# A change to a kernel

A Trainium2 kernel in raw Bass. Each change is traced through the code before it is run; then its result is given, and at the end why.

## The inputs

From the reference program:

~~~python
D_MODEL = 1024
BATCH = 1
SEQ = 512
DEPTH = 2
DEC_BATCH = 8
DEC_SEQ = 1
PAST_LEN = 256
PAGE_SIZE = 128
N_PAGES = PAST_LEN // PAGE_SIZE
HEAD_DIM = 64
W_A = D_MODEL // 2
W_B = D_MODEL - W_A
H_A = W_A // HEAD_DIM
H_B = W_B // HEAD_DIM
H_IDX = 4
D_IDX = 64
TOPK_MAX = 256
D_FF = 4 * D_MODEL
ROPE_THETA = 10000.0
EPS = 1e-6
Q_BLOCK = 128
RET_CHUNK = 128
COL_SIZES = (W_A, W_A, W_A, H_IDX * D_IDX, D_IDX, H_IDX, W_B, W_B, W_B, W_B)
N_IN = sum(COL_SIZES)
kernel_name = "hymba_dsa_retention_decoder_step"
F32 = jnp.float32
_drawn_inputs = setup_inputs
def setup_inputs(seed: int = 0) -> dict:
    key = jax.random.key(seed)
    ks = jax.random.split(key, 20)
    used = DEC_BATCH * N_PAGES
    n_pool = used + max(1, used // 4)
    nrm = jax.random.normal
    def gain(k, shape):
        return 1.0 + 0.05 * nrm(k, shape, F32)
    page_table = jax.random.permutation(ks[0], n_pool)[:used].reshape(DEC_BATCH, N_PAGES).astype(jnp.int32)
    return {
        "x_prompt": nrm(ks[1], (BATCH, SEQ, D_MODEL), F32),
        "x_sample": nrm(ks[2], (DEC_BATCH, DEC_SEQ, D_MODEL), F32),
        "cache_k": nrm(ks[3], (DEPTH, n_pool, PAGE_SIZE, H_A, HEAD_DIM), F32),
        "cache_v": nrm(ks[4], (DEPTH, n_pool, PAGE_SIZE, H_A, HEAD_DIM), F32),
        "cache_kidx": nrm(ks[5], (DEPTH, n_pool, PAGE_SIZE, D_IDX), F32),
        "state_ret": nrm(ks[6], (DEPTH, DEC_BATCH, H_B, HEAD_DIM, HEAD_DIM), F32),
        "page_table": page_table,
        "w_in": nrm(ks[7], (DEPTH, D_MODEL, N_IN), F32) * D_MODEL ** -0.5,
        "w_out": nrm(ks[8], (DEPTH, D_MODEL, D_MODEL), F32) * D_MODEL ** -0.5,
        "g_ret": gain(ks[9], (DEPTH, W_B)),
        "g_mix_pre": gain(ks[10], (DEPTH, D_MODEL)),
        "g_mix_post": gain(ks[11], (DEPTH, D_MODEL)),
        "g_ffn_pre": gain(ks[12], (DEPTH, D_MODEL)),
        "g_ffn_post": gain(ks[13], (DEPTH, D_MODEL)),
        "w_up": nrm(ks[14], (DEPTH, D_MODEL, D_FF), F32) * D_MODEL ** -0.5,
        "w_down": nrm(ks[15], (DEPTH, D_FF, D_MODEL), F32) * D_FF ** -0.5,
    }
def setup_inputs(seed=0):
    import zlib
    import numpy as np
    out = dict(_drawn_inputs(seed))
    spreads = {}
    factors = {}
    for name, (base, spread) in spreads.items():
        noise = np.random.default_rng([zlib.crc32(name.encode()), seed]).standard_normal(out[name].shape)
        drawn = base * np.exp(spread * noise) if base else spread * noise
        out[name] = __import__('jax').numpy.asarray(drawn.astype(out[name].dtype))
    for name, factor in factors.items():
        out[name] = (out[name] * factor).astype(out[name].dtype)
    return out
~~~

## The kernel

This version passes the check below. Parts that the changes do not touch are left out, as marked.

~~~python
import numpy as np
import concourse.bass as bass
from concourse import mybir
from contextlib import ExitStack
F32 = mybir.dt.float32
I32 = mybir.dt.int32
ALU = mybir.AluOpType
ACT = mybir.ActivationFunctionType
AX_X = mybir.AxisListType.X
D = 1024
DEPTH = 2
SEQ = 512
NB = 8
PAGE = 128
NPAGES = 2
PAST = PAGE * NPAGES
L = PAST + 1
HD = 64
NH = 8
NI = 4
FF = 4 * D
P = 128
KD = D // P
TOK = SEQ + NB
HALVES = (slice(0, SEQ // 2), slice(SEQ // 2, TOK))
WIDE = TOK - SEQ // 2
NT = SEQ // P
TILES = NT + 1
TOPK_P = min(256, SEQ // 4)
TOPK_S = min(256, L // 4)
W = 512
# ... lines 32 to 34 left out
UNIT = 2048
SLOTS = 4
U_PROJ, U_OUT, U_HALF, U_UP = 16, 4, 4, 8
U_FFN = U_PROJ + U_OUT + U_HALF
UNITS = U_FFN + 4 * U_UP
# ... lines 40 to 46 stand in the diff
CSLOTS = 4
EPS = 1e-6
# ... lines 49 to 62 left out
def parts_of(c):
    return len(BLOCKS) if c in BLOCKED else TILES
def done_base(c):
    return sum(parts_of(m) for m in range(c))
def read_base(c):
    return sum(1 if m in BLOCKED else TILES for m in range(c))
# ... lines 69 to 74 stand in the diff
    if c in BLOCKED:
        return 8 if BLOCKS[i] else 4
# ... lines 77 to 120 left out
BANKS = [dict(X=EARLY_X[q], **{r: EARLY_BANKS[(3 * q + i) % 8] for i, r in enumerate("YWZ")}) for q in range(EARLY)]
# ... lines 122 to 145 left out
def down_ready(q, which):
    p = STAGES[q][2]
    if p < 2:
# ... lines 149 to 158 stand in the diff
    ssc_read=1, sbias_ready=1, smx_ready=2, sp_ready=2, om_ready=2, att_read=32, p_ready=32, gate_ready=5,
    kbd_ready=4, attm_ready=8, sbd_ready=4, qtd_ready=3, o_read=5, gvar_ready=5, b_ready=5, sret_ready=1, sopart=1,
    rstd_ready=6, x_ready=32, hn_ready=16, ht_ready=16, u2_ready=24, u3_ready=24, c22_ready=24, c21_ready=24,
    c12_ready=24, ft_ready=64, c11_dve=4, dn_ready=16, knew_done=8, gain_ready=5, osq_ready=5,
    pads_ready=2, sq_used=54, s_ready=96, kidx_in=256, gains_in=32, state_in=16, out_ki=32, out_k=32, out_v=32,
# ... lines 164 to 179 left out
    def up(sem):
        n[sem.num] = n.get(sem.num, 0) + 1
        return n[sem.num]
    return n, up
def build(nc, x, w_idx, w_all, gains, g_first, g_ret, cache_k, cache_v, cache_ki, state, pages, tab_cos, tab_sin,
# ... lines 185 to 187 left out
    with ctx:
# ... lines 189 to 191 left out
        h_feat = sb("h_feat", [P, KD, TOK])
# ... lines 193 to 196 left out
        arena = sb("arena", [P, BIG + CSLOTS * 4 * L + 3 * W + 256 + 384 + 512])
# ... lines 198 to 210 left out
        zr = [part(TILES * W, n=W) for _ in range(2)]
        v_tok = part(TILES * W, n=W)
        gate = part(TILES * W, n=W)
        qT = part(4 * SEQ, n=SEQ)
        kbd = part(NT * W, n=W)
        mix_flat = mix.rearrange("p j n -> p (j n)")
# ... lines 217 to 226 left out
        top8 = sb("top8", [P, 8])
# ... lines 228 to 237 left out
        gate_flat = gate.rearrange("p t n -> p (t n)")
        mix_high = mix[:, 4:8, :].rearrange("p j n -> p (j n)")
        kbd_flat = kbd.rearrange("p t n -> p (t n)")
        def quarter(a, at):
# ... lines 242 to 248 stand in the diff
        s_tmp = s_sb[0][:, 0:4 * HD].rearrange("p (h d) -> p h d", d=HD)
        neg_mx = sb("neg_mx", [P, 2])
        rsum = sb("rsum", [P, P_SLOTS]); rinv = sb("rinv", [P, 2])
        gn_mu = sb("gn_mu", [P, TILES, NH]); gn_var = sb("gn_var", [P, TILES, NH])
# ... lines 253 to 267 left out
        qs = sb("qs", [P, NB, P]); kTs = sb("kTs", [P, 4, NB])
# ... lines 269 to 271 left out
        last_in1 = quarter(caches, 3072)
# ... lines 273 to 286 left out
        ps = ctx.enter_context(nc.psum_tensor("ps", [P, 8, 512], F32))
        per_layer = {}
        def sem(name):
            s = ctx.enter_context(nc.semaphore(name))
            if name in PER_LAYER:
                per_layer[s.num] = PER_LAYER[name]
            return s
# ... lines 294 to 300 left out
        first_h = sem("first_h")
# ... lines 302 to 311 left out
        stat_mm = sem("stat_mm")
        std_ready = sem("std_ready")
        rstd_ready = sem("rstd_ready")
        tok_mm = sem("tok_mm")
        tok_std = sem("tok_std")
        rtok_ready = sem("rtok_ready")
        h_ready = sem("h_ready")
        proj_done = sem("proj_done")
        proj_read = sem("proj_read")
        proj_p1 = sem("proj_p1")
        proj_c11 = sem("proj_c11")
        proj_p5 = sem("proj_p5")
        proj_u2 = sem("proj_u2")
        proj_u3 = sem("proj_u3")
        proj_c22 = sem("proj_c22")
        proj_c12 = sem("proj_c12")
# ... lines 328 to 334 stand in the diff
        tr_read = sem("tr_read")
        ts_mm = sem("ts_mm")
        ts_read = sem("ts_read")
        dot_mm = sem("dot_mm")
        dot_read = sem("dot_read")
        comb_done = sem("comb_done")
        sdot_mm = sem("sdot_mm")
        srelu_done = sem("srelu_done")
        wx_ready = sem("wx_ready")
        wm_mm = sem("wm_mm")
        wm_ready = sem("wm_ready")
        ssc_mm = sem("ssc_mm")
# ... lines 347 to 350 left out
        cache_used = sem("cache_used")
# ... lines 352 to 369 left out
        sig_ready = sem("sig_ready")
# ... lines 371 to 391 left out
        st_mm = sem("st_mm")
# ... lines 393 to 411 left out
        out_ki = sem("out_ki")
# ... lines 413 to 416 left out
        act_step = sem("act_step")
# ... lines 418 to 431 left out
        now = [0]
# ... lines 433 to 437 left out
        def bank_taken(c, i):
# ... lines 439 to 441 left out
            if n < TILES + 2:
                return proj_read, 2
            return block_read(c, i - 2) if i >= 2 else block_read(c - 1, parts_of(c - 1) + i - 2)
        def chunk_block(c, which):
            a, b = int(which[0]) - 1, int(which[1]) - 1
# ... lines 447 to 453 stand in the diff
        def product_bank(c, n):
            return ps[:, bank_of(c, BLOCKS.index(n)), 0:W].rearrange("p (t n) -> p t n", t=2)
        def product_at(c, n):
            return done_base(c) + BLOCKS.index(n) + 1
        def past(s):
            return now[0] * per_layer.get(s.num, 0)
# ... lines 460 to 581 left out
        def _(pe):
# ... lines 583 to 632 left out
            def project(c, between):
                width = W if c else W_IDX
                for i, t in enumerate(tile_order(c)):
# ... lines 636 to 645 left out
                    for k in range(KD):
# ... lines 647 to 650 left out
                        if t < NT:
# ... lines 652 to 654 left out
                            if half_here:
                                if k == KD - 1:
                                    last.then_inc(proj_done, 1)
# ... lines 658 to 662 left out
                            between(i, k)
# ... lines 664 to 673 stand in the diff
                    if i < 2:
                        unit_here(2 * c + i)
                    taken, value = bank_taken(c, i)
# ... lines 677 to 692 stand in the diff
                        if n == 0:
# ... lines 694 to 702 stand in the diff
                            between(i, k)
                    last.then_inc(proj_done, 1)
                    between(i, KD - 1)
            def transpose_group(z, c0, c1):
                g = counts.get(tr_mm.num, 0) - past(tr_mm)
                if g >= 2:
                    pe.wait_ge(tr_read, past(tr_read) + g - 1)
# ... lines 710 to 713 left out
            def transpose_sample(z, cols):
                for i, (c0, c1) in enumerate(cols):
                    last = nc.tensor.transpose(ps[0:c1 - c0, 7, i * NB:(i + 1) * NB], z[0:NB, NT, c0:c1], idn[0:NB, 0:NB])
                last.then_inc(ts_mm, 1)
            pairs = [(i * P, (i + 1) * P) for i in range(4)]
            heads = [(i * HD, (i + 1) * HD) for i in range(NI + 1)]
            def beside_idx(i, k):
                if now[0]:
                    if (i, k) == (0, 3):
                        last_stats(now[0] - 1)
                    if (i, k) == (1, KD - 1):
                        pe.wait_ge(sq_used, past(sq_used) - PER_LAYER["sq_used"] + square_number(now[0] - 1, 5, 0, KD - 1)[1])
                        token_sums(0)
                    if (i, k) == (2, KD - 1):
# ... lines 728 to 734 stand in the diff
                    pe.wait_ge(rope_done, past(rope_done) + TILES)
# ... lines 736 to 744 stand in the diff
                    else:
                        pe.wait_ge(dot_read, past(dot_read) + j)
                    for e in range(2):
# ... lines 748 to 756 stand in the diff
                    last.then_inc(sdot_mm, 1)
            def beside_k(i, k):
                if (i, k) == (0, 3):
# ... lines 760 to 762 left out
                    last.then_inc(wm_mm, 1)
                if (i, k) == (0, KD - 1):
                    pe.wait_ge(wm_ready, past(wm_ready) + 1)
                    pe.wait_ge(srelu_done, past(srelu_done) + 1)
                    for g in range(2):
                        last = mm(ps[0:NB, 6, P:P + L], wm[:, g, :], rs[:, g, :], start=(g == 0), stop=(g == 1))
                    last.then_inc(ssc_mm, 1)
                if (i, k) == (1, KD - 1):
                    pe.wait_ge(rope_done, past(rope_done) + 2 * TILES)
# ... lines 772 to 778 stand in the diff
                if (i, k) == (2, 1):
                    pe.wait_ge(rope_done, past(rope_done) + 3 * TILES)
                    pe.wait_ge(ts_read, past(ts_read) + 2)
                    transpose_group(zr[0], *pairs[0])
# ... lines 783 to 984 left out
            def product(q, n):
# ... lines 986 to 1012 left out
                last.then_inc(st_mm, 1)
            for l in range(DEPTH):
                now[0] = l
# ... lines 1016 to 1022 stand in the diff
                project_blocks(5, beside_kb)
                project_blocks(6, lambda i, k: beside_heads(6, i, k))
                project(7, beside_vb)
                for n in range(2 * KD):
                    if n == 0:
                        pe.wait_ge(as_read, past(as_read) + 1)
                        pe.wait_ge(bt_read, past(bt_read) + 2)
                        pe.wait_ge(proj_read, past(proj_read) + read_base(CHUNKS))
# ... lines 1031 to 1066 left out
        def _(act):
# ... lines 1068 to 1088 left out
            def square(norm, h, k, src):
# ... lines 1090 to 1096 left out
                else:
                    if added >= 3:
                        act.wait_ge(sq_used, past(sq_used) + added - 2)
                    dst = sqr[added % 2][:, 0:span(h)]
# ... lines 1101 to 1129 left out
            def evacuate(c, i):
                t = NT if c in BLOCKED else tile_order(c)[i]
                r = rows(t)
                if (c, i) in ((0, 0), (0, 2)):
                    act.wait_ge(rtok_ready, past(rtok_ready) + (2 if i else 1))
                act.wait_ge(proj_done, past(proj_done) + done_base(c) + i + 1)
                if c in (3, 7):
                    dst, sc = v_tok[0:r, t, :], 0
# ... lines 1138 to 1146 stand in the diff
                    rr, end = slice(32 * g, 32 * g + r), (W if c else W_IDX - NI)
                    if c1 > end:
                        nc.scalar.activation(wi[0:r, t, :], ps[rr, bank_of(c, i), end - c0:c1 - c0], ACT.Copy,
                                             scale=rtok[rr, 2, t:t + 1]).then_inc(act_step, 1)
                        act.wait_ge(act_step, up(act_step))
                        c1 = end
                    done = proj_read if g == len(pieces) - 1 else act_step
                    nc.scalar.activation(dst[:, c0:c1], ps[rr, bank_of(c, i), 0:c1 - c0], ACT.Copy,
                                         scale=rtok[rr, sc, t:t + 1]).then_inc(done, 1)
                    act.wait_ge(done, up(done))
# ... lines 1157 to 1163 left out
            def take_p1(c):
                if c == 5:
                    act.wait_ge(out_k, past(out_k) + 32)
                act.wait_ge(proj_done, past(proj_done) + product_at(c, 1))
                nc.scalar.activation(quad_of(c, "21"), product_bank(c, 1), ACT.Copy).then_inc(proj_p1, 1)
                act.wait_ge(proj_p1, up(proj_p1))
            def take_p5(c):
                act.wait_ge(proj_done, past(proj_done) + product_at(c, 5))
                nc.scalar.activation(quad_of(c, "22"), product_bank(c, 5), ACT.Copy).then_inc(proj_p5, 1)
                act.wait_ge(proj_p5, up(proj_p5))
# ... lines 1174 to 1181 left out
            def take_first(c):
                act.wait_ge(proj_done, past(proj_done) + product_at(c, 2))
                scaled(c, "11", product_bank(c, 2), proj_c11)
            def scale_quad(c, which, summed):
                act.wait_ge(summed, past(summed) + BLOCKED.index(c) + 1)
                scaled(c, which, quad_of(c, which), proj_scaled)
# ... lines 1188 to 1278 left out
            def take_c11(q):
                m, h = quad(q, "11")
                act.wait_ge(st_mm, past(st_mm) + product_number(q, 2))
                src = ps[:, BANKS[q]["X"], 0:SEQ // 2]
# ... lines 1283 to 1299 left out
            def final_square(q, which):
                m, h = quad(q, which)
                act.wait_ge(dn_ready, past(dn_ready) + down_ready(q, which))
                square(4, h, m, osb[:, m, HALVES[h]])
            for l in range(DEPTH):
                now[0] = l
                if l == 0:
                    token_roots(0)
                    token_roots(1)
                    for i in range(2):
# ... lines 1310 to 1324 stand in the diff
                    if j >= 2:
# ... lines 1326 to 1349 stand in the diff
                evacuate(3, 1)
                take_groups([kT[:, 0, :], kT[:, 1, :]])
                act.wait_ge(ts_mm, past(ts_mm) + 3)
                nc.scalar.activation(kTs[:], ps[:, 7, 0:4 * NB].rearrange("p (h b) -> p h b", b=NB), ACT.Copy).then_inc(ts_read, 1)
                act.wait_ge(ts_read, up(ts_read))
                take_groups([kT[:, 2, :], kT[:, 3, :]])
                act.dma_start(k_out[bass.ds(l, 1)].rearrange("a (t p) n -> p (a t) n", p=P), zr[0][:, 0:NT, :]).then_inc(out_k, 16)
                act.dma_start(ks_out[bass.ds(l, 1)].rearrange("a p n -> (a p) n"), zr[0][0:NB, NT, :]).then_inc(out_k, 16)
# ... lines 1358 to 1540 left out
        def _(dve):
# ... lines 1542 to 1562 left out
            def rope(c, i):
                nh = NH if c else NI + 1
                t, r = i, rows(i)
                if c in BLOCKED:
                    if t < NT:
                        dve.wait_ge(proj_scaled, past(proj_scaled) + 3 * BLOCKED.index(c) + (3 if t < 2 else 2))
                    else:
                        dve.wait_ge(proj_read, past(proj_read) + read_base(c) + 1)
                    z = tokens_of(c)
                    src = z[0:r, t, :]
# ... lines 1573 to 1579 stand in the diff
                cs = cosT[0:r, t:t + 1, :].to_broadcast([r, nh, HD])
                sn = sinT[0:r, t:t + 1, :].to_broadcast([r, nh, HD])
                v.tensor_tensor(t2[:, :, 0:32], a[:, :, 32:64], sn[:, :, 0:32], ALU.mult).then_inc(dve_step, 1)
                dve.wait_ge(dve_step, up(dve_step))
                v.tensor_tensor(t2[:, :, 32:64], a[:, :, 0:32], sn[:, :, 32:64], ALU.mult).then_inc(dve_step, 1)
                dve.wait_ge(dve_step, up(dve_step))
                v.tensor_tensor(zt.rearrange("p (h d) -> p h d", d=HD), a, cs, ALU.mult).then_inc(dve_step, 1)
                dve.wait_ge(dve_step, up(dve_step))
                v.tensor_tensor(zt, zt, rope_tmp[0:r, 0:nh * HD], ALU.add).then_inc(rope_done, 1)
                dve.wait_ge(rope_done, up(rope_done))
            def chunk_u2(c):
                dve.wait_ge(proj_p1, past(proj_p1) + BLOCKED.index(c) + 1)
                dve.wait_ge(proj_done, past(proj_done) + product_at(c, 6))
                v.tensor_tensor(quad_of(c, "12"), product_bank(c, 6), quad_of(c, "21"), ALU.add).then_inc(proj_u2, 1)
                dve.wait_ge(proj_u2, up(proj_u2))
            def chunk_u3(c):
                dve.wait_ge(proj_done, past(proj_done) + product_at(c, 7))
                v.tensor_tensor(quad_of(c, "21"), product_bank(c, 7), quad_of(c, "21"), ALU.add).then_inc(proj_u3, 1)
                dve.wait_ge(proj_u3, up(proj_u3))
            def chunk_c22(c):
                dve.wait_ge(proj_p5, past(proj_p5) + BLOCKED.index(c) + 1)
                v.tensor_tensor(quad_of(c, "22"), quad_of(c, "22"), quad_of(c, "21"), ALU.add).then_inc(proj_c22, 1)
                dve.wait_ge(proj_c22, up(proj_c22))
            def chunk_c12(c):
                dve.wait_ge(proj_done, past(proj_done) + product_at(c, 3))
                v.tensor_tensor(quad_of(c, "12"), product_bank(c, 3), quad_of(c, "12"), ALU.add).then_inc(proj_c12, 1)
                dve.wait_ge(proj_c12, up(proj_c12))
            def chunk_c21(c):
                dve.wait_ge(proj_done, past(proj_done) + product_at(c, 4))
                v.tensor_tensor(quad_of(c, "21"), quad_of(c, "21"), product_bank(c, 4), ALU.subtract).then_inc(proj_c21, 1)
                dve.wait_ge(proj_c21, up(proj_c21))
            def combine(j):
                b, h = 1 + j // NI, j % NI
                dve.wait_ge(dot_read, past(dot_read) + j + 1)
                r = s_sb[j % 2][:, 0:(b + 1) * P]
                if h == 0:
                    v.tensor_scalar(sc[b], r, wi[:, b, 0:1], None, ALU.mult).then_inc(comb_done, 1)
                    dve.wait_ge(comb_done, up(comb_done))
                else:
                    v.scalar_tensor_tensor(sc[b], r, wi[:, b, h:h + 1], sc[b], ALU.mult, ALU.add).then_inc(comb_done, 1)
                    dve.wait_ge(comb_done, up(comb_done))
                if h == NI - 1:
                    v.tensor_tensor(sc[b][:, b * P:(b + 1) * P], sc[b][:, b * P:(b + 1) * P], causal_bias[:], ALU.add).then_inc(dve_step, 1)
                    dve.wait_ge(dve_step, up(dve_step))
            def select_top(w, t8, rounds):
                for _ in range(rounds):
                    v.max(t8, w).then_inc(dve_step, 1)
                    dve.wait_ge(dve_step, up(dve_step))
                    v.match_replace(w, t8, w, MARK).then_inc(dve_step, 1)
                    dve.wait_ge(dve_step, up(dve_step))
            def block_mask(b):
                v.tensor_scalar(sc[b], sc[b], MARK, NEG, ALU.not_equal, ALU.mult).then_inc(bias_ready, 1)
                dve.wait_ge(bias_ready, up(bias_ready))
# ... lines 1633 to 1819 left out
                v.tensor_tensor(o, o if adds_up(q) else u3s[q % 2], ps[:, BANKS[q]["W"], 0:WIDE], ALU.add).then_inc(c22_ready, 1)
# ... lines 1821 to 1829 left out
                v.tensor_tensor(o, o if adds_up(q) else u2s[q % 2], ps[:, BANKS[q]["W"], 0:WIDE], ALU.add).then_inc(c12_ready, 1)
# ... lines 1831 to 1854 left out
            def ahead(c, i):
                if i == 7:
                    chunk_c12(c)
                if i == 0:
                    chunk_c21(c - 1)
                if i == 4:
                    chunk_u2(c)
# ... lines 1862 to 1883 stand in the diff
                if (c, i, s) == (4, 6, 1):
                    own_values(1)
# ... lines 1886 to 1892 stand in the diff
                if (c, i, s) == (6, 6, 0):
                    decayed_keys(2)
                if (c, i, s) == (6, 6, 1):
                    decayed_keys(3)
# ... lines 1897 to 1903 stand in the diff
                rope(0, 0)
                rope(0, 1)
# ... lines 1906 to 1911 left out
                wv = wi[0:NB, NT:TILES, :]
                v.tensor_tensor(wx[:].rearrange("b g (q h) -> b (g q) h", h=32)[:, :, 0:NI],
# ... lines 1914 to 1926 stand in the diff
                rope(2, 0)
                select_top(sc[1], top8[:], TOPK_P // 8 - 6)
                block_mask(1)
                rope(2, 1)
                dve.wait_ge(ssc_mm, past(ssc_mm) + 1)
# ... lines 1932 to 1936 left out
                rope(2, 2)
                select_top(sc[2], top8[:], 3)
                rope(2, 3)
                select_top(sc[2], top8[:], 3)
# ... lines 1941 to 1947 stand in the diff
                    dve.wait_ge(dve_step, up(dve_step))
                    v.tensor_scalar(nms[:, g:g + 1], mxs[:, g:g + 1], -ATT_SCALE, None, ALU.mult).then_inc(smx_ready, 1)
                    dve.wait_ge(smx_ready, up(smx_ready))
                select_top(sc[3], top8[:], 2)
                for g in range(2):
# ... lines 1953 to 1955 left out
                    v.tensor_scalar(ps_s[:, g, :], ps_s[:, g, :], ris[:, g:g + 1], None, ALU.mult).then_inc(sp_ready, 1)
# ... lines 1957 to 1964 stand in the diff
                rope(4, NT)
# ... lines 1966 to 2073 left out
        def _(pool):
# ... lines 2075 to 2092 left out
            def sum_pair(q, n):
# ... lines 2094 to 2099 left out
                if n == 4 and q >= EARLY:
                    pool.wait_ge(st_mm, past(st_mm) + product_number(q, 2))
                a11, a12, a21, a22 = (block_at(q, which) for which in ("11", "12", "21", "22"))
                s1, s2 = sums_at(q, 1), sums_at(q, 2)
                dst, in0, in1, op = {1: (s1, a21, a22, ALU.add), 2: (s2, s1, a11, ALU.subtract),
                                     3: (a21, a11, a21, ALU.subtract), 4: (a12, a12, s2, ALU.subtract)}[n]
                nc.gpsimd.tensor_tensor(dst, in0, in1, op).then_inc(s_ready, 1)
# ... lines 2107 to 2135 stand in the diff
                    pool.wait_ge(proj_done, past(proj_done) + product_at(c, 0))
# ... lines 2137 to 2144 stand in the diff
            def weight_sums(q):
                sum_pair(q, 1)
# ... lines 2147 to 2150 left out
            for l in range(DEPTH):
                now[0] = l
                pool.wait_ge(ts_read, past(ts_read) + 3)
                for b in range(NB):
                    if b >= CSLOTS:
                        pool.wait_ge(cache_used, past(cache_used) + b - CSLOTS + 1)
                    kc = cring[b % CSLOTS][:].rearrange("p (h k) -> p h k", k=L)
# ... lines 2158 to 2165 stand in the diff
                chunk_sum(4, 3)
                chunk_sum(4, 4)
# ... lines 2168 to 2295 left out
~~~

## The check

Each version is built for the chip and then run in the instruction-level simulator with its race detector on. The run must end, and the outputs must be finite and agree with the reference within bounds. A version can fail by a data race, a semaphore race, a deadlock, NaN or inf, wrong values, a read of memory that it has not written, or a refusal by the build. The simulator fills memory that was never written with NaN and refuses most reads of bytes that still belong to an earlier tile.

## Change 1, to the kernel above

~~~diff
--- before.py
+++ after.py
@@ -40,7 +40,7 @@
 CHUNKS = 8
 CONSTS = 10
 FT = 16
-BLOCKED = (4, 5, 6)
+BLOCKED = (1, 4, 5, 6)
 BLOCKS = (1, 0, 2, 6, 5, 7, 3, 4)
 ATT_STEPS = NT * NH + 4
 P_SLOTS = 4
@@ -69,6 +69,7 @@
 def bank_of(c, i):
     n = done_base(c) + i
     return (0, 1, 2, 3, 5)[n] if n < TILES else n % 2
+DOTS = [(3, 2), (4, 0), (4, 6), (5, 4), (6, 2), (7, 0)]
 ATT_BLOCKS = [(4, 6), (4, 7)] + [(5, i) for i in range(len(BLOCKS))] + [(6, i) for i in range(len(BLOCKS))]
 GATE_ORDER = [NT, 2, 3, 0, 1]
 def block_cost(c, i):
@@ -149,10 +150,10 @@
         return 4 * p + ("11", "22", "21", "12").index(which) + 1
     return 9 + ("11", "21", "22", "12").index(which) // 2 * 4 + {"11": 2 * p - 4, "21": 2 * p - 3, "22": p - 2, "12": p}[which]
 PER_LAYER = dict(
-    proj_done=49, tok_mm=2, tr_mm=19, ts_mm=3, dot_mm=12, sdot_mm=1, wm_mm=1, ssc_mm=1, cache_used=16,
+    proj_done=52, tok_mm=2, tr_mm=19, ts_mm=3, dot_mm=12, sdot_mm=1, wm_mm=1, ssc_mm=1, cache_used=16,
     vrep_mm=1, spt_mm=1, att_mm=32, pt_mm=32, pv_mm=32, as_mm=1, ra_mm=8, su_mm=4, o_mm=4, bt_mm=5, mt_done=16,
-    stat_mm=6, st_mm=168, tok_std=6, proj_read=28, proj_p1=3, proj_c11=3, proj_p5=3, proj_u2=3, proj_u3=3, proj_c22=3, proj_c12=3,
-    proj_c21=3, proj_scaled=9, in_sums=20, chunk_sums=32, gate_sums=4, sig_ready=5, tr_read=19, ts_read=3, dot_read=12, srelu_done=1,
+    stat_mm=6, st_mm=168, tok_std=6, proj_read=24, proj_p1=4, proj_c11=4, proj_p5=4, proj_u2=4, proj_u3=4, proj_c22=4, proj_c12=4,
+    proj_c21=4, proj_scaled=12, first_sums=4, in_sums=12, chunk_sums=32, block_sums=8, sig_ready=5, tr_read=19, ts_read=3, dot_read=12, srelu_done=1,
     wm_ready=1, sp_exp=2, vrep_ready=2, spt_ready=1, p_exp=32, pt_ready=32, as_read=1, blk_read=4,
     gstd_ready=5, bt_read=5, sq_ready=64, wo_read=16, std_ready=6, h_ready=32, p1_ready=24, c11_act=20, f11_ready=16,
     f22_ready=16, f21_ready=16, f12_ready=16, rtok_ready=2, rope_done=25, wx_ready=1, comb_done=12, bias_ready=3,
@@ -242,7 +243,8 @@
             return a[:, at:at + 4 * 2 * P].rearrange("p (k n) -> p k n", n=2 * P)
         in1, in2, in3, in4 = quarter(gate_flat, 3 * W), quarter(mix_high, 0), quarter(mix_high, 2 * W), quarter(temps, 0)
         gate_tmp = [mix_high[:, t * W:(t + 1) * W] for t in range(NT)]
-        cs1, cs2 = quarter(kbd_flat, 0), quarter(kbd_flat, 2 * W)
+        first_in1, first_in4 = quarter(mix_flat, 0), quarter(mix_flat, 2 * W)
+        first_cs, cs = [[quarter(a, 2 * i * W) for i in range(2)] for a in (qT.rearrange("p h n -> p (h n)"), kbd_flat)]
         raw = [temps[:, i * W:(i + 1) * W] for i in range(3)]
         rt = p_sb
         s_bd = sb("s_bd", [P, 4, P])
@@ -328,7 +330,8 @@
         proj_c21 = sem("proj_c21")
         proj_scaled = sem("proj_scaled")
         in_sums = sem("in_sums")
-        gate_sums = sem("gate_sums")
+        block_sums = sem("block_sums")
+        first_sums = sem("first_sums")
         chunk_sums = sem("chunk_sums")
         rope_done = sem("rope_done")
         tr_mm = sem("tr_mm")
@@ -447,7 +450,9 @@
             v = wring[(2 * c + b) % SLOTS][:].rearrange("p (k n) -> p k n", n=W)
             return v[:, :, a * 2 * P:(a + 1) * 2 * P]
         def tokens_of(c):
-            return {4: zr[1], 5: zr[0], 6: gate}[c]
+            return {1: zr[1], 4: zr[1], 5: zr[0], 6: gate}[c]
+        def sums_of_chunk(c):
+            return first_cs if c == 1 else cs
         def quad_of(c, which):
             a, b = int(which[0]) - 1, int(which[1]) - 1
             return tokens_of(c)[:, 2 * b:2 * b + 2, a * 2 * P:(a + 1) * 2 * P]
@@ -664,10 +669,10 @@
                     last.then_inc(proj_done, 1)
                     between(i, KD - 1)
             def sums_here(c, n):
-                if c == 6:
-                    pe.wait_ge(gate_sums, past(gate_sums) + n)
+                if c in (1, 6):
+                    pe.wait_ge(block_sums, past(block_sums) + (4 if c == 6 else 0) + n)
                 else:
-                    pe.wait_ge(chunk_sums, past(chunk_sums) + 4 * (4 * BLOCKED.index(c) + n))
+                    pe.wait_ge(chunk_sums, past(chunk_sums) + 4 * (4 * (c - 4) + n))
             def project_blocks(c, between):
                 q = BLOCKED.index(c)
                 for i, n in enumerate(BLOCKS):
@@ -677,16 +682,20 @@
                     pe.wait_ge(taken, past(taken) + value)
                     if n == 6:
                         sums_here(c, 2)
-                        pe.wait_ge(in_sums, past(in_sums) + 4 * 2)
-                    if n == 5 and c == 6:
-                        pe.wait_ge(in_sums, past(in_sums) + 4 * 5)
+                        pe.wait_ge(first_sums, past(first_sums) + 2)
+                    if n == 5 and c == 1:
+                        pe.wait_ge(first_sums, past(first_sums) + 1)
+                    if n == 5 and c > 1:
+                        pe.wait_ge(in_sums, past(in_sums) + 4 * (3 if c == 6 else 1))
                     if n == 7:
                         sums_here(c, 3)
-                        pe.wait_ge(in_sums, past(in_sums) + 4 * 3)
+                        pe.wait_ge(first_sums, past(first_sums) + 3)
                     if n == 3:
                         sums_here(c, 4)
-                    if n == 4:
-                        pe.wait_ge(in_sums, past(in_sums) + 4 * 4)
+                    if n == 4 and c == 1:
+                        pe.wait_ge(first_sums, past(first_sums) + 4)
+                    if n == 4 and c > 1:
+                        pe.wait_ge(in_sums, past(in_sums) + 4 * 2)
                     for k in range(KD):
                         t, j = divmod(k, 4)
                         low, high = slice(t * P, (t + 1) * P), slice((t + 2) * P, (t + 3) * P)
@@ -694,9 +703,9 @@
                             last = sample_tile(c, i, k)
                         else:
                             a = {1: chunk_block(c, "11"), 2: chunk_block(c, "12"), 3: chunk_block(c, "12"),
-                                 4: chunk_block(c, "22"), 5: cs1, 6: cs2, 7: chunk_block(c, "21")}[n][:, j, :]
-                            b = {1: h_feat[:, j, low], 2: h_feat[:, 4 + j, low], 3: h_feat[:, 4 + j, high], 4: in4[:, j, low],
-                                 5: (last_in1 if c == 6 else in1)[:, j, low], 6: in2[:, j, low], 7: in3[:, j, low]}[n]
+                                 4: chunk_block(c, "22"), 5: sums_of_chunk(c)[0], 6: sums_of_chunk(c)[1], 7: chunk_block(c, "21")}[n][:, j, :]
+                            b = {1: h_feat[:, j, low], 2: h_feat[:, 4 + j, low], 3: h_feat[:, 4 + j, high], 4: (first_in4 if c == 1 else in4)[:, j, low],
+                                 5: {1: first_in1, 6: last_in1}.get(c, in1)[:, j, low], 6: in2[:, j, low], 7: in3[:, j, low]}[n]
                             last = mm(product_bank(c, n)[:, t, :], b, a, start=(opens(n) and k == 0), stop=(j == 3),
                                       skip_group_check=True)
                         if k < KD - 1:
@@ -728,7 +737,7 @@
                         pe.wait_ge(sq_used, past(sq_used) - PER_LAYER["sq_used"] + square_number(now[0] - 1, 5, 1, KD - 1)[1])
                         token_sums(1)
             def beside_q(i, k):
-                if (i, k) == (0, KD - 1):
+                if (i, k) == (2, 3):
                     if now[0] == 0:
                         pe.wait_ge(const_in, 16 * CONSTS)
                         pe.wait_ge(zeroed, 1)
@@ -736,9 +745,10 @@
                     transpose_group(zr[0], 0, P)
                     transpose_group(zr[0], P, 2 * P)
                     transpose_sample(zr[0], heads)
+                if (i, k) == (2, 5):
                     transpose_group(zr[0], 2 * P, 2 * P + HD)
-                if 1 <= i <= 3 and k % 4 == 1:
-                    j = 4 * (i - 1) + k // 2
+                if (i, k) in DOTS:
+                    j = 2 * DOTS.index((i, k))
                     b, h = 1 + j // NI, j % NI
                     if j == 0:
                         pe.wait_ge(tr_read, past(tr_read) + 3)
@@ -748,9 +758,12 @@
                         rr = slice(e * HD, (e + 1) * HD)
                         mm(ps[:, 4 + e, 0:(b + 1) * P], qiT[rr, h // 2, b * P:(b + 1) * P], kdup[rr, 0:b + 1, :],
                            start=True, stop=True).then_inc(dot_mm, 1)
-                if (i, k) == (3, KD - 1):
+                if (i, k) == (6, 5):
+                    pe.wait_ge(rope_done, past(rope_done) + TILES + 1)
+                    pe.wait_ge(ts_read, past(ts_read) + 1)
+                    transpose_sample(zr[1], pairs)
+                if (i, k) == (7, 4):
                     pe.wait_ge(kidx_in, past(kidx_in) + 16 * NB * NPAGES)
-                    pe.wait_ge(ts_read, past(ts_read) + 1)
                     for b in range(NB):
                         last = mm(ps[32 * (b % 4):32 * (b % 4) + 32, 2 + b // 4, 0:L], qis[:, b, :], kit[:, b, :],
                                   start=True, stop=True)
@@ -772,7 +785,6 @@
                     pe.wait_ge(dot_read, past(dot_read) + 3 * NI)
                     transpose_group(zr[1], *pairs[0])
                     transpose_group(zr[1], *pairs[1])
-                    transpose_sample(zr[1], pairs)
                 if (i, k) in ((2, 1), (2, 3)):
                     transpose_group(zr[1], *pairs[2 + k // 2])
             def beside_v(i, k):
@@ -1016,7 +1028,7 @@
                 if l == 0:
                     first_chunk()
                 project(0, beside_idx)
-                project(1, beside_q)
+                project_blocks(1, beside_q)
                 project(2, beside_k)
                 project(3, beside_v)
                 project_blocks(4, beside_qb)
@@ -1138,9 +1150,9 @@
                 elif c in BLOCKED:
                     dst, sc = tokens_of(c)[0:r, t, :], (1 if c == 5 else 0)
                 else:
-                    m = c * TILES + t
+                    m = (TILES if c else 0) + t
                     if m >= 3:
-                        act.wait_ge(rope_done, past(rope_done) + m - 2)
+                        act.wait_ge(rope_done, past(rope_done) + m - 2 + (TILES if m - 3 >= TILES else 0))
                     dst, sc = raw[m % 3][0:r, 0:(W if c else W_IDX - NI)], 0
                 pieces = sample_cols(c) if t == NT else [(0, W if c else W_IDX)]
                 for g, (c0, c1) in enumerate(pieces):
@@ -1310,15 +1322,15 @@
                         evacuate(0, i)
                 for i in range(2, TILES):
                     evacuate(0, i)
-                evacuate(1, 0)
+                take_p1(1)
+                evacuate(1, 1)
                 take_groups([qiT[:, 0, :], qiT[:, 1, :], kdup])
                 act.wait_ge(ts_mm, past(ts_mm) + 1)
                 nc.scalar.activation(qis[:, :, 0:NI], ps[0:HD, 7, 0:NI * NB].rearrange("p (h b) -> p b h", b=NB), ACT.Copy).then_inc(act_step, 1)
                 act.wait_ge(act_step, up(act_step))
                 nc.scalar.activation(kit[:, :, PAST], ps[0:HD, 7, NI * NB:(NI + 1) * NB], ACT.Copy).then_inc(ts_read, 1)
                 act.wait_ge(ts_read, up(ts_read))
-                act.dma_start(ki_out[bass.ds(l, 1)].rearrange("a (t p) n -> p (a t) n", p=P), zr[0][:, 0:NT, NI * HD:(NI + 1) * HD]).then_inc(out_ki, 16)
-                act.dma_start(kis_out[bass.ds(l, 1)].rearrange("a p n -> (a p) n"), zr[0][0:NB, NT, NI * HD:(NI + 1) * HD]).then_inc(out_ki, 16)
+                take_first(1)
                 for j in range(3 * NI):
                     b = 1 + j // NI
                     act.wait_ge(dot_mm, past(dot_mm) + j + 1)
@@ -1326,24 +1338,30 @@
                         act.wait_ge(comb_done, past(comb_done) + j - 1)
                     nc.scalar.activation(s_sb[j % 2][:, 0:(b + 1) * P], ps[:, 4 + j % 2, 0:(b + 1) * P], ACT.Relu).then_inc(dot_read, 1)
                     act.wait_ge(dot_read, up(dot_read))
-                    if j % 4 == 3:
-                        evacuate(1, 1 + j // 4)
+                    if j == 3:
+                        act.dma_start(ki_out[bass.ds(l, 1)].rearrange("a (t p) n -> p (a t) n", p=P), zr[0][:, 0:NT, NI * HD:(NI + 1) * HD]).then_inc(out_ki, 16)
+                        act.dma_start(kis_out[bass.ds(l, 1)].rearrange("a p n -> (a p) n"), zr[0][0:NB, NT, NI * HD:(NI + 1) * HD]).then_inc(out_ki, 16)
+                    if j == 5:
+                        take_p5(1)
+                    if j == 9:
+                        scale_quad(1, "22", proj_c22)
+                act.wait_ge(ts_mm, past(ts_mm) + 2)
+                q_s = ps[:, 7, 0:4 * NB].rearrange("p (h b) -> p b h", b=NB)
+                nc.scalar.activation(qs[0:HD, :, 0:103:34], q_s[0:HD], ACT.Copy).then_inc(act_step, 1)
+                act.wait_ge(act_step, up(act_step))
+                nc.scalar.activation(qs[HD:P, :, 1:104:34], q_s[HD:P], ACT.Copy).then_inc(ts_read, 1)
+                act.wait_ge(ts_read, up(ts_read))
+                scale_quad(1, "12", proj_c12)
                 act.wait_ge(sdot_mm, past(sdot_mm) + 1)
                 nc.scalar.activation(rs[:], ps[:, 2:4, 0:L], ACT.Relu).then_inc(srelu_done, 1)
                 act.wait_ge(srelu_done, up(srelu_done))
-                evacuate(1, 4)
+                scale_quad(1, "21", proj_c21)
                 act.wait_ge(wm_mm, past(wm_mm) + 1)
                 nc.scalar.activation(wm[:], ps[:, 6, 64:64 + 2 * NB].rearrange("p (g b) -> p g b", g=2), ACT.Copy).then_inc(wm_ready, 1)
                 act.wait_ge(wm_ready, up(wm_ready))
                 evacuate(2, 0)
                 evacuate(2, 1)
                 take_groups([qT[:, h, :] for h in range(4)])
-                act.wait_ge(ts_mm, past(ts_mm) + 2)
-                q_s = ps[:, 7, 0:4 * NB].rearrange("p (h b) -> p b h", b=NB)
-                nc.scalar.activation(qs[0:HD, :, 0:103:34], q_s[0:HD], ACT.Copy).then_inc(act_step, 1)
-                act.wait_ge(act_step, up(act_step))
-                nc.scalar.activation(qs[HD:P, :, 1:104:34], q_s[HD:P], ACT.Copy).then_inc(ts_read, 1)
-                act.wait_ge(ts_read, up(ts_read))
                 for i in range(2, TILES):
                     evacuate(2, i)
                 evacuate(3, 0)
@@ -1573,7 +1591,7 @@
                 else:
                     dve.wait_ge(proj_read, past(proj_read) + read_base(c) + t + 1)
                     z = zr[c % 2]
-                    src = raw[(c * TILES + t) % 3][0:r, 0:nh * HD]
+                    src = raw[((TILES if c else 0) + t) % 3][0:r, 0:nh * HD]
                 a = src.rearrange("p (h d) -> p h d", d=HD)
                 zt = z[0:r, t, 0:nh * HD]
                 t2 = rope_tmp[0:r, 0:nh * HD].rearrange("p (h d) -> p h d", d=HD)
@@ -1862,22 +1880,38 @@
                 if c > 4 and i == 6:
                     chunk_u3(c)
                     chunk_c22(c)
-            def weight_sum(n):
+            def weight_sum(c, n):
                 if n == 1:
-                    for u in (12, 13):
+                    for u in (2 * c, 2 * c + 1):
                         dve.wait_ge(w_slot[u % SLOTS], past(w_slot[u % SLOTS]) + 16 * (u // SLOTS + (u % SLOTS >= 2)))
-                    dve.wait_ge(chunk_sums, past(chunk_sums) + 4 * 4 * 2)
-                    dve.wait_ge(proj_done, past(proj_done) + product_at(5, 5))
+                    if c == 6:
+                        dve.wait_ge(chunk_sums, past(chunk_sums) + 4 * 4 * 2)
+                        dve.wait_ge(proj_done, past(proj_done) + product_at(5, 5))
                 if n == 3:
-                    dve.wait_ge(proj_done, past(proj_done) + product_at(6, 0))
+                    dve.wait_ge(proj_done, past(proj_done) + product_at(c, 0))
                 if n == 4:
-                    dve.wait_ge(proj_done, past(proj_done) + product_at(6, 2))
-                a11, a12, a21, a22 = (chunk_block(6, which) for which in ("11", "12", "21", "22"))
-                dst, in0, in1_, op = {1: (cs1, a21, a22, ALU.add), 2: (cs2, cs1, a11, ALU.subtract),
-                                      3: (a21, a11, a21, ALU.subtract), 4: (a12, a12, cs2, ALU.subtract)}[n]
-                v.tensor_tensor(dst, in0, in1_, op).then_inc(gate_sums, 1)
-                dve.wait_ge(gate_sums, up(gate_sums))
-            sums_beside = {(6, 0, 0): 1, (6, 1, 0): 2, (6, 2, 1): 3, (6, 3, 1): 4}
+                    dve.wait_ge(proj_done, past(proj_done) + product_at(c, 2))
+                a11, a12, a21, a22 = (chunk_block(c, which) for which in ("11", "12", "21", "22"))
+                s1, s2 = sums_of_chunk(c)
+                dst, in0, in1_, op = {1: (s1, a21, a22, ALU.add), 2: (s2, s1, a11, ALU.subtract),
+                                      3: (a21, a11, a21, ALU.subtract), 4: (a12, a12, s2, ALU.subtract)}[n]
+                v.tensor_tensor(dst, in0, in1_, op).then_inc(block_sums, 1)
+                dve.wait_ge(block_sums, up(block_sums))
+            def first_sum_of(n):
+                low, high = slice(0, 2 * P), slice(2 * P, SEQ)
+                if n == 1:
+                    if now[0]:
+                        dve.wait_ge(h_ready, past(h_ready))
+                    else:
+                        dve.wait_ge(first_h, KD)
+                b11, b12 = h_feat[:, 0:4, low], h_feat[:, 0:4, high]
+                b21, b22 = h_feat[:, 4:8, low], h_feat[:, 4:8, high]
+                dst, in0, in1_ = {1: (first_in1, b12, b11), 2: (in2, b22, first_in1), 3: (in3, b22, b12),
+                                  4: (first_in4, in2, b21)}[n]
+                v.tensor_tensor(dst, in0, in1_, ALU.subtract).then_inc(first_sums, 1)
+                dve.wait_ge(first_sums, up(first_sums))
+            sums_beside = {(6, 0, 0): (6, 1), (6, 1, 0): (6, 2), (6, 2, 1): (6, 3), (6, 3, 1): (6, 4)}
+            late_rounds = [(4, 7, 0), (4, 7, 1), (5, 1, 0), (5, 6, 1), (5, 7, 0), (5, 7, 1)]
             turns = {(5, 0, 1): (4, 2), (5, 2, 0): (4, 3), (5, 3, 0): (4, 0), (5, 4, 0): (4, 1), (5, 5, 0): (5, NT),
                      (6, 0, 1): (5, 2), (6, 2, 0): (5, 3), (6, 3, 0): (5, 0), (6, 4, 0): (5, 1)}
             def beside(c, i, s):
@@ -1886,7 +1920,11 @@
                 if (c, i, s) in turns:
                     rope(*turns[c, i, s])
                 if (c, i, s) in sums_beside:
-                    weight_sum(sums_beside[c, i, s])
+                    weight_sum(*sums_beside[c, i, s])
+                if (c, i, s) in late_rounds:
+                    select_top(sc[3], top8[:], 1)
+                if (c, i, s) == late_rounds[-1]:
+                    block_mask(3)
                 if (c, i, s) == (6, 5, 0):
                     decayed_keys(0)
                     decayed_keys(1)
@@ -1897,7 +1935,10 @@
             sc = masks
             for l in range(DEPTH):
                 now[0] = l
+                first_sum_of(1)
+                first_sum_of(2)
                 if l == 0:
+                    first_sum_of(3)
                     token_scales(0)
                     token_scales(1)
                     dve.wait_ge(tabs_in, 32)
@@ -1914,13 +1955,38 @@
                                 exps[:].rearrange("b g (q h) -> b (g q) h", h=32)[:, :, 0:NI],
                                 wv.to_broadcast([NB, NB, NI]), ALU.mult).then_inc(wx_ready, 1)
                 dve.wait_ge(wx_ready, up(wx_ready))
+                weight_sum(1, 1)
+                weight_sum(1, 2)
+                if l:
+                    first_sum_of(3)
+                weight_sum(1, 3)
+                weight_sum(1, 4)
+                combine(0)
+                combine(1)
+                chunk_u2(1)
+                combine(2)
+                combine(3)
+                rope(1, NT)
+                combine(4)
+                combine(5)
+                first_sum_of(4)
+                chunk_u3(1)
+                chunk_c22(1)
+                combine(6)
+                combine(7)
+                select_top(sc[1], top8[:], 1)
+                combine(8)
+                combine(9)
+                chunk_c12(1)
+                combine(10)
+                combine(11)
+                select_top(sc[1], top8[:], 1)
+                rope(1, 2)
+                chunk_c21(1)
+                rope(1, 3)
                 rope(1, 0)
-                for j in range(3 * NI):
-                    combine(j)
-                    if j % 4 == 3:
-                        rope(1, 1 + j // 4)
-                rope(1, 4)
-                select_top(sc[1], top8[:], 6)
+                rope(1, 1)
+                select_top(sc[1], top8[:], 4)
                 dve.wait_ge(out_ki, past(out_ki) + 32)
                 dve.wait_ge(tr_mm, past(tr_mm) + 3)
                 dve.wait_ge(ts_mm, past(ts_mm) + 1)
@@ -1941,7 +2007,7 @@
                 rope(2, 4)
                 select_top(sc[2], top8[:], TOPK_P // 8 - 6)
                 block_mask(2)
-                select_top(sc[3], top8[:], 9)
+                select_top(sc[3], top8[:], 3)
                 for g in range(2):
                     dve.wait_ge(cache_used, past(cache_used) + 4 * g + 4)
                     v.reduce_max(mxs[:, g:g + 1], ps[:, 2 + g, 0:L], AX_X).then_inc(dve_step, 1)
@@ -1957,8 +2023,7 @@
                     dve.wait_ge(sp_ready, up(sp_ready))
                 select_top(sc[3], top8[:], 4)
                 chunk_u2(4)
-                select_top(sc[3], top8[:], TOPK_P // 8 - 15)
-                block_mask(3)
+                select_top(sc[3], top8[:], TOPK_P // 8 - 9 - len(late_rounds))
                 own_values(0)
                 chunk_u3(4)
                 chunk_c22(4)
@@ -2107,29 +2172,23 @@
                 pool.wait_ge(s_ready, up(s_ready))
             def input_sum(n):
                 low, high = slice(0, 2 * P), slice(2 * P, SEQ)
-                if n == 1:
-                    if now[0]:
-                        pool.wait_ge(h_ready, past(h_ready))
-                    else:
-                        pool.wait_ge(first_h, KD)
                 if n == 4:
                     pool.wait_ge(rope_done, past(rope_done) + 3 * TILES)
+                    pool.wait_ge(first_sums, past(first_sums) + 2)
                 b11, b12 = h_feat[:, 0:4, low], h_feat[:, 0:4, high]
-                b21, b22 = h_feat[:, 4:8, low], h_feat[:, 4:8, high]
+                b21 = h_feat[:, 4:8, low]
                 if n == 5:
                     pool.wait_ge(cache_used, past(cache_used) + 2 * NB)
-                dst, in0, in1_ = {1: (in1, b12, b11), 2: (in2, b22, in1), 3: (in3, b22, b12), 4: (in4, in2, b21),
-                                  5: (last_in1, b12, b11)}[n]
+                dst, in0, in1_ = {1: (in1, b12, b11), 4: (in4, in2, b21), 5: (last_in1, b12, b11)}[n]
                 for e in range(4):
                     nc.gpsimd.tensor_tensor(dst[:, e], in0[:, e], in1_[:, e], ALU.subtract).then_inc(in_sums, 1)
                     pool.wait_ge(in_sums, up(in_sums))
             def chunk_sum(c, n):
-                q = BLOCKED.index(c)
                 if n == 1:
                     for u in (2 * c, 2 * c + 1):
                         pool.wait_ge(w_slot[u % SLOTS], past(w_slot[u % SLOTS]) + 16 * (u // SLOTS + (u % SLOTS >= 2)))
-                    if q:
-                        pool.wait_ge(proj_done, past(proj_done) + product_at(BLOCKED[q - 1], 5))
+                    if c == 5:
+                        pool.wait_ge(proj_done, past(proj_done) + product_at(4, 5))
                     else:
                         pool.wait_ge(dot_mm, past(dot_mm) + 3 * NI)
                 if n == 3:
@@ -2137,8 +2196,9 @@
                 if n == 4:
                     pool.wait_ge(proj_done, past(proj_done) + product_at(c, 2))
                 a11, a12, a21, a22 = (chunk_block(c, which) for which in ("11", "12", "21", "22"))
-                dst, in0, in1_, op = {1: (cs1, a21, a22, ALU.add), 2: (cs2, cs1, a11, ALU.subtract),
-                                      3: (a21, a11, a21, ALU.subtract), 4: (a12, a12, cs2, ALU.subtract)}[n]
+                s1, s2 = sums_of_chunk(c)
+                dst, in0, in1_, op = {1: (s1, a21, a22, ALU.add), 2: (s2, s1, a11, ALU.subtract),
+                                      3: (a21, a11, a21, ALU.subtract), 4: (a12, a12, s2, ALU.subtract)}[n]
                 for e in range(4):
                     nc.gpsimd.tensor_tensor(dst[:, e], in0[:, e], in1_[:, e], op).then_inc(chunk_sums, 1)
                     pool.wait_ge(chunk_sums, up(chunk_sums))
@@ -2158,8 +2218,6 @@
                     nc.gpsimd.tensor_copy(kc[:, :, PAST], kTs[:, :, b]).then_inc(knew_done, 1)
                     pool.wait_ge(knew_done, up(knew_done))
                 input_sum(1)
-                input_sum(2)
-                input_sum(3)
                 chunk_sum(4, 1)
                 chunk_sum(4, 2)
                 input_sum(4)
~~~

### Trace

**Step 1. Hunks, in order.**
- `BLOCKED` gains chunk 1. `DOTS` lists six (i, k) places.
- `PER_LAYER`: proj_done 52, proj_read 24, proj_p1 to proj_c21 at 4, proj_scaled 12, first_sums 4, in_sums 12, block_sums 8.
- Views: `first_in1` and `first_in4` over mix, `first_cs` over qT, `cs` over kbd.
- Semaphores: `block_sums` and `first_sums` appear, `gate_sums` goes.
- `tokens_of(1)` is zr[1]. `sums_of_chunk` is new.
- PE: new waits and operands in `project_blocks`; `beside_q` is re-placed; zr[1]'s sample transpose moves from `beside_k` to (6, 5).
- ACT: raw slot index; take_p1, take_first, take_p5 and scale_quad for chunk 1; q_s moved.
- DVE: `weight_sum(c, n)`, `first_sum_of`, late top-k rounds, new order.
- Pool: input sums 2 and 3 dropped, `chunk_sum` only for chunks 4 and 5.

**Step 2. Per-layer totals.** Five tiles on chunks 0, 2, 3, 7 and eight parts on 1, 4, 5, 6 give 20+32=52. proj_read gives 20+4=24. in_sums: inputs 1, 4, 5 at four each, 12. chunk_sums: two chunks, four sums, four pieces, 32. block_sums: two chunks of four, 8. All agree with the table.

**Step 3. PSUM banks of chunk 1.** done_base(1)=5, so parts 0 to 7 take banks 1,0,1,0,1,0,1,0. Parts 0 and 1 wait `proj_read, 2`, which frees banks 0 and 1 from chunk 0. From part 2 on, `block_read(c, i - 2)` names the last reader of the same bank. Product 2 adds onto product 1 in bank 1, as parts 0 and 2 always share parity. Chunk 2 starts at n=13, bank 1, and waits on part 6 (also bank 1). Later chunks flip parity, but every shown use goes through `bank_of`. The body of block_read is left out.

**Step 4. Operands of the products.** Product 5 reads `first_in1` after first_sums 1, product 6 reads in2 after 2, product 7 reads in3 after 3, product 4 reads `first_in4` after 4. Is each count tied to its own sum? DVE issues 1, 2, 3, 4 in that order in both layers, waiting each time. The formulas equal the old Pool ones: in2 = b22 − first_in1, in4 = in2 − b21. Both inputs are in SBUF and all four outputs too, so they are legal on VectorE.

**Step 5. Weights changed in place.** Units 2 and 3 give `16 * (0 + 1)` = 16 on slots 2 and 3. Sum 3 overwrites block 21 after `product_at(c, 0)`=7, when the sample product is done; products 1 and 2 read only 11 and 12. Sum 4 overwrites 12 after product 2. Products 7 and 3 wait for block_sums 3 and 4. Chunk 6 adds 4 to the count. Those orderings hold.

**Step 6. Lifetime of the new views.** quarter spans 1024 columns. `first_cs` fills qT's 2048 exactly. ACT rewrites qT only after chunk 2's transposes, which PE issues after products 5, 6 and 3; product 3 waited block_sums 4, so DVE's read of s2 is finished too. `first_in4` ends at column 2048 of mix, before mix_high if a row is W or TOK wide. In layer 1 DVE waits `past(h_ready)` before writing. Aliases of mix and qT in the arena, and one branch of `square`, are left out; nothing printed shows a conflict.

**Step 7. Could the new interleaving deadlock?** Parts 0, 1 and 2 need chunk 0's evacuations, weights, take_p1 and rope_done 5. At (2, 5) the third group needs tr_read 1; ACT reaches take_groups after take_p1 and evacuate(1, 1), whose products are already done. DVE's sums 3 and 4 need parts 1 and 2. Part 3 uses sums 2, and (3, 2) issues dots 0 and 1. Part 4 needs proj_c11, which ACT gives before the dots. Dots at (4, 0) need dot_read 2, at (4, 6) need 4.

**Step 8. The middle and the end.** DVE's chunk_u2 needs part 3; part 5 needs chunk_u2, which stands before combine(2). ACT at j=5 takes product 5 (part 4). DVE after combine(5) waits for product 7 (part 5); its dot at (5, 4) needs dot_read 6, which ACT reaches with comb_done 4. ACT j=9 then waits c22, produced before combine(6). Part 6 has dots 8, 9, and at (6, 5) rope_done 6, given by rope(1, NT) long before. chunk_c12 needs part 6; ACT j=10 needs comb_done 9, met by combine(8). rope(1, 2) needs proj_scaled 2; ACT gives it after ts_mm 2 and c12. chunk_c21 needs part 7, then scale 21 follows, then rope(1, 0). No cycle appears.

**Step 9. Does the quadrant count match the tiles?** Quads 22 and 12 cover tiles 2 and 3, scaled first and second; 21 covers tiles 0 and 1, third. rope waits 2 for tiles 2 and 3, 3 for tiles 0 and 1. This matches, with quad 11 on proj_c11 earlier in ACT's own order.

**Step 10. Raw ring.** Chunk 2 uses m=5..9. m=5 reuses slot 2 of m=2 and waits rope_done 3. m=8 reuses m=5, whose rope is number 11: 8−2+5=11. DVE reads `(TILES if c else 0) + t`, the same index.

**Step 11. Transposes and bank 7.** The zr[1] sample transpose waits ts_read 1, and the next bank-7 write waits ts_read 2, which ACT posts after reading q_s. The sample dots at (7, 4) lose their own ts_read wait, but (6, 5) makes it earlier on PE. Head dots in banks 4 and 5 wait tr_read 3, after all of chunk 0 is evacuated; banks 2 and 3 likewise.

**Step 12. Top-k rounds.** sc[1]: 1+1+4+10=16, the first after combine(3) has added the causal bias. sc[3]: 3+2+4+1+6=16. block_mask(3) now comes at (5, 7, 1), roughly attention step 20 of 36, if block_cost spreads steps evenly; the fourth query block would start at step 24. The step assignment is partly left out. bias_ready still reaches 3.

**Step 13. Pool without its waits.** input_sum(1) drops first_h and h_ready, yet follows `ts_read` 3, which depends on PE, then rope, then DVE's own wait for h. input_sum(4) waits first_sums 2 for in2, and rope_done 15 for temps. in_sums values 4, 8, 12 match products 5, 4 and chunk 6's 5.

**Step 14. Forecast.** No fault has been found in the printed lines. The riskiest new access is DVE's early write into mix and qT; `dve.wait_ge(h_ready, past(h_ready))` closes it for layer 1, and the transposes behind block_sums 4 close its end. The remaining doubt is hidden aliasing and the placing of late mask rounds. The version is expected to pass.

Verdict before the run: it passes the check (chance of passing: 77 in 100).

### Result

The version passed the check.

## Why change 1 passed

A near version read memory that it had not written, or went out of bounds:

~~~text
RuntimeError: Attempt to read data for sbuf tensor arena (id: 13) accessed memory that's partially uninitialized
~~~

From that version to this one:

~~~diff
--- before.py
+++ after.py
@@ -1592,5 +1592,5 @@
                     dve.wait_ge(proj_read, past(proj_read) + read_base(c) + t + 1)
                     z = zr[c % 2]
-                    src = raw[(c * TILES + t) % 3][0:r, 0:nh * HD]
+                    src = raw[((TILES if c else 0) + t) % 3][0:r, 0:nh * HD]
                 a = src.rearrange("p (h d) -> p h d", d=HD)
                 zt = z[0:r, t, 0:nh * HD]
~~~

The easiest place to break is the three-slot `raw` ring. With chunk 1 blocked, only chunks 0 and 2 use it. ACT now numbers its writes `m = (TILES if c else 0) + t`, so chunk 2's tiles are m = 5 to 9, in slots 2, 0, 1, 2, 0. DVE must read under the same number, and `raw[((TILES if c else 0) + t) % 3]` does.

The near version read `raw[(c * TILES + t) % 3]`. For chunk 0 both forms agree. For chunk 2 it gives 10 to 14, slots 1, 2, 0, 1, 2, always a slot other than the one ACT filled for that tile. The first such read, `rope(2, 0)`, wants 512 columns of slot 1. Chunk 0 filled only 320 there (`W_IDX - NI`), and its wait, proj_read 7, does not cover m = 7, the first 512-column write to slot 1. The message names `arena` as partially uninitialized. It does not name the instruction, so `rope(2, 0)` in layer 0 is the likely reader.

The kernel before the change used `c * TILES + t` on both engines, so its slots agreed. The rule comes from the code and the checker: a wait on a count guards the intended tile only where writer and reader number its slot alike, and here never-written bytes may not be read.

The trace in hindsight. The forecast was right. Step 10 decided it: it took m = 5 to 9, recounted the reuse wait as 8 − 2 + 5 = 11, and matched ACT's index to DVE's. That is the exact line that differs in the near version, although step 14 ranked the early writes into mix and qT as riskier. Step 12's "roughly attention step 20 of 36" was a guess at left-out step placement, and steps 3 and 6 rested on the unprinted block_read, arena aliases and a `square` branch. The simulator pass settles these doubts for the simulator only; a chip was not run.

To carry over. When a stage is taken out of a shared ring buffer, recompute the slot index for every remaining stage on both the writing and the reading engine, because a semaphore count can stay right while the slot it stands for is wrong.
